# A change to a kernel

A Trainium2 kernel in raw Bass. Each change is traced through the code before it is run; then its result is given, and at the end why.

## The inputs

From the reference program:

~~~python
D_MODEL = 1024
BATCH = 1
SEQ = 512
DEPTH = 2
DEC_BATCH = 8
DEC_SEQ = 1
PAST_LEN = 512
PAGE_SIZE = 128
N_EVEN = (DEPTH + 1) // 2
N_ODD = DEPTH // 2
RMS_EPS = 1e-6
NEG = -1e30
HEAD_DIM = 64
A_HEADS = 8
A_WIDTH = A_HEADS * HEAD_DIM
A_BRANCHES = ((128, 1), (512, 4), (2048, 16))
A_MAX_WINDOW = 2048
A_KEYS = 128
A_BLOCK = 128
POOL_WINDOWS = (2, 4, 8, 16)
POOL_GROUPS = 4
POOL_WIDTH = D_MODEL - A_WIDTH
POOL_GROUP_DIM = POOL_WIDTH // POOL_GROUPS
POOL_HIST = max(POOL_WINDOWS) - 1
EVEN_IN = 3 * A_WIDTH + POOL_WIDTH
EVEN_MIX = A_WIDTH + POOL_WIDTH
GDN_HEADS = 8
GDN_DK = 128
GDN_DV = 128
GDN_QK = GDN_HEADS * GDN_DK
GDN_VW = GDN_HEADS * GDN_DV
GDN_CONV_CH = 2 * GDN_QK + GDN_VW
CONV_WIDTH = 4
GDN_CHUNK = 64
ODD_IN = GDN_CONV_CH + GDN_VW + 2 * GDN_HEADS
FFN_HIDDEN = -(-8 * D_MODEL // (3 * 256)) * 256
kernel_name = 'hybrid_dilated_pool_gdn_decoder_step'
F32 = jnp.float32
~~~

The reference program's inputs, by name, type and shape:

~~~text
x_prompt: float32 [1, 512, 1024]
x_sample: float32 [8, 1, 1024]
state_a_k: float32 [1, 8, 512, 8, 64]
state_a_v: float32 [1, 8, 512, 8, 64]
state_pool: float32 [1, 8, 15, 512]
state_conv: float32 [1, 8, 3, 3072]
state_gdn: float32 [1, 8, 8, 128, 128]
norm_mix: float32 [2, 1024]
norm_ffn: float32 [2, 1024]
w_in_a: float32 [1, 1024, 2048]
w_out_a: float32 [1, 1024, 1024]
w_pool: float32 [1, 4, 128, 128]
pool_scale: float32 [1, 512]
w_in_c: float32 [1, 1024, 4112]
w_conv_c: float32 [1, 4, 3072]
a_log_c: float32 [1, 8]
dt_bias_c: float32 [1, 8]
norm_out_c: float32 [1, 128]
w_out_c: float32 [1, 1024, 1024]
w_ffn_gate: float32 [2, 1024, 2816]
w_ffn_up: float32 [2, 1024, 2816]
w_ffn_down: float32 [2, 2816, 1024]
norm_final: float32 [1024]
~~~

## The kernel

This version passes the check below. Parts that the changes do not touch are left out, as marked.

~~~python
import math
from contextlib import ExitStack
import concourse.bass as bass
import numpy as np
from concourse import mybir
F32 = mybir.dt.float32
F32R = mybir.dt.float32r
ALU = mybir.AluOpType
ACT = mybir.ActivationFunctionType
AX = mybir.AxisListType
P = 128
D_MODEL = 1024
SEQ = 512
NS = 8
T = SEQ + NS
TH = T // 2
KD = D_MODEL // P
HEADS = 8
HD = 64
A_W = HEADS * HD
PAST = 512
POOL_HIST = 15
POOL_WINDOWS = (2, 4, 8, 16)
QB = SEQ // P
# ... lines 25 to 27 left out
GH = 8
CONV = 4
QK = GH * P
SLOT = 2048
LEVELS = (1, 2, 4, 8, 16, 32, 64)
# ... lines 33 to 35 left out
KEYS_B = 96
# ... lines 37 to 40 left out
N_FFN = 2 * FT + KD * len(PARTS)
N_IN_C = N_FFN0 + N_FFN
# ... lines 43 to 47 left out
C_ID = 0
# ... lines 49 to 51 left out
G_LEVEL = 0
# ... lines 53 to 88 left out
def decode_table():
    dist = [PAST - t for t in range(PAST - KEYS_A, PAST)] + [PAST - 4 * r for r in range(KEYS_B)] + [0]
    rows = [[8.0 * (log_count(d) - slope(h) * d) for d in dist] for _ in range(NS) for h in range(HEADS)]
    return np.asarray(rows, np.float32)
def pool_table():
    rows = [[1.0 / min(t + 1, w) for t in range(SEQ)] + [1.0 / w] * NS for w in POOL_WINDOWS]
# ... lines 95 to 101 left out
        self.sem, self.names, self.n = sem, {x: n for n, x in enumerate(names)}, 0
        assert len(self.names) == len(names)
    def at(self, name, turn=0):
        return turn * len(self.names) + self.names[name] + 1
    def all(self, turn=1):
        return turn * len(self.names)
    def done(self, name, instruction):
        assert self.names[name] == self.n % len(self.names), (name, self.n)
        self.n += 1
        instruction.then_inc(self.sem, 1)
def build(nc, a, o):
    ctx = ExitStack()
    with ctx:
        def sem(name):
            return ctx.enter_context(nc.semaphore(name))
# ... lines 117 to 122 stand in the diff
        wconv = sb("wconv", [CONV, 3 * GH])
        rstd = sb("rstd", T)
        ssum = sb("ssum", T)
        sq = sb("sq", [2, T])
# ... lines 127 to 142 left out
        with ExitStack() as s:
# ... lines 144 to 163 left out
            with ExitStack() as s1:
# ... lines 165 to 169 left out
                pooled = sb("pooled", [2, T], F32, s1)
        with ExitStack() as s:
            gate_n = sb("gate_n", T, F32, s)
            gate_s = sb("gate_s", T, F32, s)
# ... lines 174 to 180 stand in the diff
            cprod = sb("cprod", [3 * GH, NS], F32, s)
            rows = sb("rows", T, F32, s)
            acol = sb("acol", 4, F32, s)
            tokcols = sb("tokcols", [QB, 64], F32, s)
# ... lines 185 to 194 left out
            with ExitStack() as s1:
                qn = sb("qn", T, F32, s1)
                kn = sb("kn", T, F32, s1)
                rowsel = sb("rowsel", T, F32, s1)
                gcb = sb("gcb", T, F32, s1)
                egb = sb("egb", T, F32, s1)
                betab = sb("betab", T, F32, s1)
# ... lines 202 to 208 stand in the diff
                    rqk = sb("rqk", [2, T], F32, s2)
                with ExitStack() as s2:
                    lev = sb("lev", [2, QB, P], F32, s2)
                    sb("unused", 2 * (T - SEQ), F32, s2)
                    tinv = sb("tinv", [QB, P], F32, s2)
                    tinvT = sb("tinvT", [QB, P], F32, s2)
                    sb("unused2", 2 * (T - SEQ), F32, s2)
                    qg = sb("qg", T, F32, s2)
                    kbg = sb("kbg", T, F32, s2)
                    attT = sb("attT", [QB, P], F32, s2)
                    vb = sb("vb", [QB, P], F32, s2)
                    kdec = sb("kdec", [QB, P], F32, s2)
                    t_all = sb("t_all", [QB, P], F32, s2)
                    kq = sb("kq", [NS, 2], F32, s2)
                    sm = sb("sm", [7, NS], F32, s2)
                    state = sb("state", P, F32, s2)
# ... lines 225 to 235 stand in the diff
        acc = ctx.enter_context(nc.psum_tensor("acc", [P, 4, 512], F32))
        aux = ctx.enter_context(nc.psum_tensor("aux", [P, 4, 512], F32))
        def halves(x):
# ... lines 239 to 244 stand in the diff
            return acc[:, 2 * slot:2 * slot + 2, 0:TH]
        def auxv(pair):
            return aux[:, 2 * pair:2 * pair + 2, 0:TH]
        def column(tensor, n):
            return tensor[:, n:n + 1] if isinstance(n, int) else tensor[:, bass.ds(n, 1)]
        ident = const[:, C_ID:C_ID + P]
# ... lines 251 to 330 left out
        at = {e: Steps(sem(f"mix_{e}"), n) for e, n in
              {"pe": pe_att, "dve": dve_att, "act": act_att, "pool": pool_att}.items()}
        pre = {e: Steps(sem(f"pre_{e}"), n) for e, n in {
            "pe": ["chist0", "chist1", "ab", "rows_turned"],
# ... lines 335 to 343 stand in the diff
            "act": ["tap_q", "tap_k", "silu_q", "silu_k", "silu_g"],
# ... lines 345 to 357 stand in the diff
            "pe": ["v0", "o0", "s0"] + [f"{x}{c}" for c in range(1, QB) for x in ("ks", "v", "o", "s")] + ["dx", "dqk", "dk_turned", "dv_turned", "osum", "outer"],
            "act": [f"v{c}" for c in range(QB)] + ["oT", "o_sq", "o_ln", "o_rs", "g_hi"],
            "dve": ["s0", "r1", "s1", "r2", "s2", "r3", "s3", "dv", "dqk", "do", "d_rows", "dvexp", "s_new", "on", "og", "g_lo"],
# ... lines 361 to 371 left out
        def _(sp):
# ... lines 373 to 386 left out
            sp.dma_start(o["conv_sample"][0, :, 0:CONV - 2, :], a["state_conv"][0, :, 1:CONV - 1, :]).then_inc(copied, 16)
            def cached(dst, src, b0, signal):
                cache = src[0, b0:b0 + 4].rearrange("b t h d -> t b (h d)")
                sp.dma_start(dst[:, :, 0, :], cache[PAST - KEYS_A:PAST]).then_inc(signal, 16)
                sp.dma_start(dst[0:KEYS_B, :, 1, :], cache[0:PAST - KEYS_A:4]).then_inc(signal, 16)
            def own_row(dst, r, b0, signal):
                for b in range(4):
                    sp.dma_start(dst[KEYS_B:KEYS_B + 1, b, 1, :], z_tok[b0 + b:b0 + b + 1, r, :]).then_inc(signal, 16)
# ... lines 395 to 429 left out
            def turn(it, ahead=None, a_on=True, b_on=True):
# ... lines 431 to 441 left out
                if a_on:
                    sp.wait_ge(a_dve.sem, a_dve.at("z_v", it - 1))
# ... lines 444 to 485 left out
        def _(pe):
# ... lines 487 to 501 left out
            def norm_sum(k):
# ... lines 503 to 505 left out
                mm.then_inc(ss_full, 1)
# ... lines 507 to 524 left out
            U.done("par", nc.tensor.transpose(aux[:, 3, 64:64 + 96], par_rows[0:96, 1], ident[0:96, 0:96]))
# ... lines 526 to 599 left out
            def turn_probs(h, b):
# ... lines 601 to 609 left out
                for k in range(b + 1):
                    tr = nc.tensor.transpose(aux[:, 2, k * P:(k + 1) * P], prob[:, h % 2, off + k * P:off + (k + 1) * P], ident)
                A.done(f"p_turned{h}{b}", tr)
            def weigh(h, b):
# ... lines 614 to 617 left out
                for k in range(b + 1):
                    mm = nc.tensor.matmul(aux[:, 3, b * HD:(b + 1) * HD], probT[:, b % 2, k * P:(k + 1) * P],
                                          v_tok[:, k, h * HD:(h + 1) * HD], start=k == 0, stop=k == b)
                A.done(f"pv{h}{b}", mm)
            def samples(h, b):
# ... lines 623 to 638 left out
                if (h, b) == (7, 0):
                    pe.wait_ge(dve_at.sem, dve_at.at("dec_pT"))
                    pe.wait_ge(cv_in, 96)
                    for sample in range(NS):
# ... lines 643 to 645 left out
                        for t in range(4):
                            c = (t * NS + sample) * 2
                            two = slice(sample * HEADS + 2 * t, sample * HEADS + 2 * t + 2)
                            nc.tensor.matmul(acc[:, 0, c:c + 2], vals[:, sample % 4, 0, t * P:(t + 1) * P], dec_pT[:, 0, two], start=True, stop=False)
                            mm = nc.tensor.matmul(acc[:, 0, c:c + 2], vals[0:KEYS_B + 1, sample % 4, 1, t * P:(t + 1) * P],
                                                  dec_pT[0:KEYS_B + 1, 1, two], start=False, stop=True)
                    A.done("dec_out", mm)
            for h in range(HEADS + 1):
# ... lines 654 to 661 left out
                if h:
                    weigh(h - 1, QB - 1)
                    if h % 2 == 0:
                        t = h // 2 - 1
                        pe.wait_ge(dve_at.sem, dve_at.at(f"o{h - 1}"))
                        for b in range(QB):
                            tr = nc.tensor.transpose(aux[:, 2, b * P:(b + 1) * P], o_tok[:, b], ident)
# ... lines 669 to 674 left out
            R = pre["pe"]
# ... lines 676 to 678 left out
            for half in range(2):
                for t in range(12):
                    tile = 12 * half + t
                    tr = nc.tensor.transpose(aux[:, half, t * 24:(t + 1) * 24], crow[0:24, tile * P:(tile + 1) * P], ident[0:24, 0:24])
                R.done(f"chist{half}", tr)
            pe.wait_ge(pre["dve"].sem, pre["dve"].at("wab_lo"))
            for w, x, part in ((wab_hi, h_hi, 0), (wab_hi, h_lo, 1), (wab_lo, h_hi, 2)):
                pe.wait_ge(h_hi_made, KD * 3)
                pe.wait_ge(h_lo_made, KD * 3)
                for k in range(KD):
                    for b in range(2):
# ... lines 690 to 700 stand in the diff
                    pe.wait_ge(acc_read, n - 1)
                    pe.wait_ge(w_hi_made, n + 1)
                if j == 4:
                    pe.wait_ge(w_lo_made, n + 1)
                w, x = ((w_hi, h_hi), (w_hi, h_lo), (w_lo, h_hi))[j // 2]
                for k in range(4 * (j % 2), 4 * (j % 2) + 4):
                    for b in range(2):
                        last = nc.tensor.matmul(acc[:, 2 * slot + b, 0:TH], w[:, slot, k * P:(k + 1) * P],
# ... lines 709 to 720 stand in the diff
                            wait(gg["dve"], "z_q" if j == 12 else "z_k", it)
                        product_sixth(N_IN_C + 4 * it + j // 6, j // 6 % 2, j % 6)
                def tail_rows(stage, h, name, n, zslot, slot):
                    pe.wait_ge(acc_read, n + 1)
                    stage.done(f"tail_{name}", nc.tensor.transpose(acc[0:11, 2 * slot, TH:TH + P], zc[:, zslot, SEQ:CONV - 1 + T], ident))
                def spread(name, lhs, rhs):
                    for b in range(2):
                        mm = nc.tensor.matmul(aux[:, b, 0:TH], lhs, rhs[:, b * TH:(b + 1) * TH], start=True, stop=True)
                    A.done(name, mm)
                def by_chunk(name, bank, lhs, rhs):
                    for c in range(QB):
                        mm = nc.tensor.matmul(aux[:, bank, c * P:(c + 1) * P], lhs(c), rhs(c), start=True, stop=True)
                    A.done(name, mm)
                def turned(name, bank, src):
                    for c in range(QB):
                        tr = nc.tensor.transpose(aux[:, bank, c * P:(c + 1) * P], src(c), ident)
# ... lines 737 to 757 stand in the diff
                        B.done(f"ks{c}", nc.tensor.matmul(aux[:, 2, 0:P], kbg[:, c * P:(c + 1) * P], state[:], start=True, stop=True))
                def chunk_v(c):
                    if b_on:
# ... lines 761 to 763 left out
                def chunk_o(c):
                    if b_on:
                        wait(gb["act"], f"v{c}", hb)
                        if c:
                            nc.tensor.matmul(aux[:, 3, c * P:(c + 1) * P], state[:], qg[:, c * P:(c + 1) * P], start=True, stop=False)
# ... lines 769 to 777 stand in the diff
                    if b_on:
                        wait(ga["dve"], "attT", hb)
                    spread("gc", delta[0:64, G_HALF + P:G_HALF + 2 * P], rowsel[0:64])
                if b_on:
# ... lines 782 to 785 left out
                if a_on:
                    wait(ga["act"], "egb", ha)
                    spread("beta", delta[0:64, G_HALF:G_HALF + P], rowsel[0:64])
                chunk_o(0)
                weights_product(3)
                if a_on:
                    wait(ga["act"], "sq_q", ha)
# ... lines 793 to 798 stand in the diff
                    spread("ss_k", ones, sqg[:, 1])
                chunk_v(1)
                weights_product(5)
# ... lines 802 to 805 left out
                if a_on:
                    wait(ga["dve"], "kn", ha)
# ... lines 808 to 814 left out
                if a_on:
                    wait(ga["dve"], "one", ha)
# ... lines 817 to 826 left out
                if b_on:
                    pe.wait_ge(s_read, 16 * hb + 16)
                    wait(gb["dve"], f"s{QB - 1}", hb)
                    for b in range(NS):
                        mm = nc.tensor.matmul(aux[:, 2, 2 * b:2 * b + 2], s_in[:, b], kq[:, b], start=True, stop=True)
# ... lines 832 to 845 left out
                if b_on:
                    wait(gb["act"], "o_sq", hb)
                    wait(gb["dve"], "d_rows", hb)
                    for b in range(2):
                        mm = nc.tensor.matmul(auxv(1)[:, b], ones, osq[:, b * TH:(b + 1) * TH], start=True, stop=True)
# ... lines 851 to 853 left out
                if b_on:
                    wait(gb["dve"], "dvexp", hb)
                    wait(gb["act"], "o_ln", hb)
                    for b in range(2):
                        mm = nc.tensor.matmul(aux[:, 2 + b], kv_rows[0:NS, 0], dvexp[0:NS, b], start=True, stop=True)
# ... lines 859 to 871 left out
                if a_on:
                    wait(ga["act"], "silu_v", ha)
# ... lines 874 to 894 left out
            for b in range(QB + 1):
                rows_b = P if b < QB else NS
                pe.wait_ge(fd.sem, fd.at(f"y{KD - 1}") if b < 2 else fd.at(f"y_tok{b - 2}"))
                for m in range(KD):
                    tr = nc.tensor.transpose(acc[0:rows_b, m // 4 + 2 * (b % 2), (m % 4) * P:(m % 4 + 1) * P], y_fin[:, m, b * P:b * P + rows_b], ident)
                Z.done(f"y{b}", tr)
        @block.scalar
        def _(act):
            def convert(n, slot, turn):
                act.wait_ge(w_loaded[slot], 16 * turn + 16)
                if not isinstance(n, int) or n >= 2:
                    act.wait_ge(acc_full, n - 1)
                nc.scalar.activation(w_hi[:, slot], w_raw[:, slot], ACT.Copy).then_inc(w_hi_made, 1)
            def gamma(k, m):
                return column(par, KD * NORM_ROWS[k] + m)
            def norm_tile(k, m, slot, x_sem, x_at):
# ... lines 911 to 914 left out
                if k < 4:
                    nc.scalar.activation(h_hi[:, m], xT[:, m], ACT.Copy, scale=gamma(k, m)).then_inc(h_hi_made, 1)
                nc.scalar.activation(sq[:, slot], xT[:, m], ACT.Square).then_inc(sq_made, 1)
            def norm_factor(k):
                nc.scalar.preload_act_table_set("natural_log_exp_and_others")
                act.wait_ge(ss_full, k + 1)
                nc.scalar.activation(halves(rstd), auxv(0), ACT.Ln, bias=eps_col, scale=1.0 / D_MODEL).then_inc(ln_made, 1)
                act.wait_ge(ln_made, k + 1)
                nc.scalar.activation(rstd[:], rstd[:], ACT.Exp, scale=-0.5).then_inc(rstd_made, 1)
            def ffn(k, base, g_base):
                norm_factor(k)
                nc.scalar.preload_act_table_set("silu_and_others")
                for part, kt in enumerate(PARTS):
                    with act.Fori(0, kt) as i:
# ... lines 929 to 935 left out
                        nc.scalar.activation(g_hi[:, i], gu[:], ACT.Copy).then_inc(g_hi_made, 1)
# ... lines 937 to 961 left out
            act.wait_ge(up["dve"].sem, up["dve"].at("par"))
# ... lines 963 to 1008 left out
            R = pre["act"]
            norm_factor(2)
# ... lines 1011 to 1016 stand in the diff
            R.done("exp_sp", nc.scalar.activation(abt[32:40, 1], abt[32:40, 1], ACT.Exp))
            act.wait_ge(R.sem, R.at("exp_sp"))
            R.done("ln_sp", nc.scalar.activation(abt[32:40, 1], abt[32:40, 1], ACT.Ln, bias=one_col[32:40]))
            R.done("exp_a", nc.scalar.activation(acol[32:40, 2:3], acol[32:40, 0:1], ACT.Exp))
            G, A, B = gg["act"], ga["act"], gb["act"]
            def turn(it, g_on, a_on, b_on):
                ha, hb = it - 1, it - 2
# ... lines 1024 to 1033 stand in the diff
                        if c:
                            wait(gb["pe"], f"s{c - 1}", hb)
                        B.done(f"v{c}", nc.scalar.activation(vnew[:], aux[:, 2, P:2 * P], ACT.Copy))
                def last_tap(stage, name, r, h, zslot, n):
                    act.wait_ge(acc_read, n + 1)
                    apart(act)
                    stage.done(f"tap_{name}", nc.scalar.activation(y[:, r], zc[:, zslot, CONV - 1:], ACT.Copy,
                                                                   scale=column(wconv[:, CONV - 1], r * GH + h)))
                def silu(stage, name, h, out):
# ... lines 1043 to 1055 stand in the diff
                v_new(0)
                if a_on:
                    wait(gg["act"], "silu_k", ha)
                    A.done("sq_q", nc.scalar.activation(sqg[:, 0], y[:, 0], ACT.Square))
# ... lines 1060 to 1069 left out
                    wait(ga["dve"], "edk", ha)
# ... lines 1071 to 1074 left out
                if g_on:
                    convert(n0 + 2, 0, N_IN_C // 2 + 2 * it + 1)
                    if a_on:
                        wait(ga["dve"], "qn", ha)
# ... lines 1079 to 1085 left out
                if g_on:
                    convert(n0 + 3, 1, N_IN_C // 2 + 2 * it + 1)
                    if a_on:
                        wait(ga["dve"], "kn", ha)
                    last_tap(G, "k", 1, it, 1, n0 + 1)
                to_t(2)
# ... lines 1092 to 1117 stand in the diff
                    wait(gb["dve"], "og", hb)
                    apart(act)
                    B.done("g_hi", nc.scalar.activation(g_hi[:, hb], yo[:], ACT.Copy))
                if g_on:
                    act.wait_ge(acc_read, n0 + 3)
# ... lines 1123 to 1138 left out
        def _(dve):
            def convert(n, slot):
                dve.wait_ge(w_hi_made, n + 1)
                nc.vector.tensor_tensor(w_lo[:, slot], w_raw[:, slot], w_hi[:, slot].bitcast(F32), ALU.subtract).then_inc(w_lo_made, 1)
            def norm_tile(k, m, x_sem=None, x_at=None):
# ... lines 1144 to 1146 left out
                nc.vector.scalar_tensor_tensor(h_lo[:, m], xT[:, m], column(par, KD * NORM_ROWS[k] + m), h_hi[:, m].bitcast(F32),
                                               ALU.mult, ALU.subtract).then_inc(h_lo_made, 1)
            def add_to_stream(n, m, slot):
                dve.wait_ge(acc_full, n + 1)
                nc.vector.tensor_tensor(halves(xT[:, m]), accv(slot), halves(xT[:, m]), ALU.add).then_inc(acc_read, 1)
            def scaled(out, n, slot):
                dve.wait_ge(acc_full, n + 1)
                nc.vector.tensor_tensor(halves(out), accv(slot), halves(rstd), ALU.mult).then_inc(acc_read, 1)
            def ffn(k, base, g_base):
                dve.wait_ge(rstd_made, k + 1)
                for part, kt in enumerate(PARTS):
                    with dve.Fori(0, kt) as i:
# ... lines 1159 to 1165 left out
                        nc.vector.tensor_tensor(gu[:], up_n[:], gate_s[:], ALU.mult).then_inc(gu_made, 1)
# ... lines 1167 to 1185 left out
            dve.wait_ge(upe.sem, upe.at("par"))
            U.done("par", nc.vector.tensor_copy(par[:, 0:45], aux[:, 3, 0:45]))
# ... lines 1188 to 1317 left out
            R, ppe, pact, ppool = pre["dve"], pre["pe"], pre["act"], pre["pool"]
            def own(steps, name, turn=0):
                dve.wait_ge(steps.sem, steps.at(name, turn))
            dve.wait_ge(rstd_made, 3)
            own(pact, "wab_hi")
            R.done("wab_lo", nc.vector.tensor_tensor(wab_lo[:], wab_pad[:], wab_hi[:].bitcast(F32), ALU.subtract))
            for half in range(2):
# ... lines 1325 to 1330 stand in the diff
                    own(R, "sum1")
                R.done(f"prod{i}", nc.vector.tensor_tensor(dst[:], chist[:, :, :, i], wconv[:, i].unsqueeze(2).to_broadcast([P, 3 * GH, NS]), ALU.mult))
                if i:
                    own(R, f"prod{i}")
# ... lines 1335 to 1353 left out
            R.done("cum", nc.vector.tensor_tensor_scan(rows[32:40], delta[32:40, G_KEEP:G_KEEP + T], abt[32:40, 0], 0.0, ALU.mult, ALU.add))
            own(ppe, "rows_turned")
            R.done("tokcols", nc.vector.tensor_copy(tokcols[:].rearrange("p c m -> p (c m)"), aux[:, 0, 0:256]))
            G, A, B = gg["dve"], ga["dve"], gb["dve"]
            identity = ident.unsqueeze(1).to_broadcast([P, QB, P])
            def turn(it, g_on, a_on, b_on):
                ha, hb = it - 1, it - 2
                n0 = N_IN_C + 4 * it
                def wait(steps, name, h):
                    dve.wait_ge(steps.sem, steps.at(name, h))
# ... lines 1364 to 1367 left out
                def conv(stage, name, r, h, zslot):
                    wait(ga["act"] if name == "v" else gg["act"], f"tap_{name}", h)
                    for i in range(CONV - 1):
                        stage.done(f"tap_{name}{i}", nc.vector.scalar_tensor_tensor(
                            y[:, r, 0:SEQ], zc[:, zslot, i:i + SEQ], column(wconv[:, i], r * GH + h), y[:, r, 0:SEQ], ALU.mult, ALU.add))
                        wait(stage, f"tap_{name}{i}", h)
                    stage.done(f"tap_{name}3", nc.vector.tensor_tensor(y[:, r, SEQ:T], y[:, r, SEQ:T], cprod[:, r * GH + h], ALU.add))
                def rows_out(stage, name, r, h, slot):
                    wait(ga["pe"] if name == "v" else gg["pe"], f"tail_{name}", h)
                    stage.done(f"z_{name}", nc.vector.tensor_copy(z_rows[0:11, r], acc[0:11, 2 * slot, TH:TH + P]))
# ... lines 1378 to 1388 stand in the diff
                    wait(gb["pe"], f"s{c}", hb)
                    if c == 0:
                        B.done("s0", nc.vector.tensor_copy(state[:], aux[:, 2, 2 * P:3 * P]))
                    else:
                        wait(B, f"s{c - 1}", hb)
                        B.done(f"s{c}", nc.vector.scalar_tensor_tensor(state[:], state[:], sm[:, 6, c:c + 1], aux[:, 2, 2 * P:3 * P], ALU.mult, ALU.add))
                def residue(c):
# ... lines 1396 to 1410 stand in the diff
                if a_on:
                    rows_out(A, "v", 2, ha, 1)
                    wait(ga["act"], "gcb", ha)
                    A.done("diff", nc.vector.tensor_tensor(decay[:], chunks(gcb), chunk_col(32), ALU.subtract))
                    A.done("edk", nc.vector.tensor_tensor(edk[:], chunks(gcb)[:, :, P - 1], tokcols[:, :, bass.ds(32 + ha, 1)].rearrange("p c m -> p (c m)"), ALU.subtract))
# ... lines 1416 to 1418 left out
                    A.done("qn", nc.vector.tensor_tensor(qn[:], y[:, 0], rqk[:, 0], ALU.mult))
                    wait(ga["act"], "rs_k", ha)
                    A.done("kn", nc.vector.tensor_tensor(kn[:], y[:, 1], rqk[:, 1], ALU.mult))
                residue(2)
                if a_on:
                    wait(ga["act"], "decay", ha)
                    A.done("bdecay", nc.vector.scalar_tensor_tensor(bdecay[:].rearrange("p c m -> p (c m)"), betab[:, 0:SEQ], -1.0,
# ... lines 1426 to 1458 stand in the diff
                    B.done("dv", nc.vector.tensor_tensor(sm[:, 2], sm[:, 1], sx[:, :, 0], ALU.subtract))
                    wait(B, "dv", hb)
# ... lines 1461 to 1472 stand in the diff
                    wait(B, "d_rows", hb)
# ... lines 1474 to 1494 stand in the diff
                    wait(ga["pe"], "turn_k", ha)
                    wait(ga["act"], "edk", ha)
                    A.done("kdec", nc.vector.tensor_tensor(kdec[:], blocks(aux[:, 3]), edk[:].unsqueeze(2).to_broadcast([P, QB, P]), ALU.mult))
                    A.done("dkq", nc.vector.tensor_tensor(sm[:, 0], qn[:, SEQ:T], kn[:, SEQ:T], ALU.mult))
                    wait(ga["act"], "silu_v", ha)
                    A.done("dvb", nc.vector.tensor_tensor(sm[:, 1], y[:, 2, SEQ:T], betab[:, SEQ:T], ALU.mult))
# ... lines 1501 to 1506 stand in the diff
                if a_on:
# ... lines 1508 to 1523 stand in the diff
            turn(GH, False, True, True)
            turn(GH + 1, False, False, True)
            with dve.Fori(0, KD // 2) as i:
# ... lines 1527 to 1541 left out
        def _(pool):
            def add_squares(k):
# ... lines 1544 to 1547 left out
                def add(i):
                    for s in range(2):
# ... lines 1550 to 1553 left out
                        nc.gpsimd.tensor_tensor(ssum[:], ssum[:], sq[:, s], ALU.add).then_inc(ss_added, 1)
# ... lines 1555 to 1568 left out
            for g in range(4):
                pool.wait_ge(acc_read, g + 1)
                src = zT[:, 12 + g]
                for n in range(g + 1):
                    dst, s = run[:, n % 2], 1 << n
# ... lines 1574 to 1596 left out
            R = pre["pool"]
# ... lines 1598 to 1601 left out
            pool.dma_start(delta[:], a["delta_table"]).then_inc(delta_in, 16)
# ... lines 1603 to 1607 left out
            pool.wait_ge(acc_read, N_IN_C)
# ... lines 1609 to 1611 left out
            pool.wait_ge(wab_in, 16)
            pool.wait_ge(R.sem, R.at("wab_zero"))
            R.done("wab_pad_b", nc.gpsimd.tensor_copy(wab_pad[:, :, 0:GH], wab_raw[:, :, 0:GH]))
# ... lines 1615 to 1620 stand in the diff
                def wait(steps, name, h):
                    pool.wait_ge(steps.sem, steps.at(name, h))
                def level(n):
                    if a_on:
                        mask = delta[:, G_LEVEL + n * P:G_LEVEL + (n + 1) * P].unsqueeze(1).to_broadcast([P, QB, P])
                        A.done(f"lev{n}", nc.gpsimd.tensor_tensor(lev[:, n % 2], lowT[:], mask, ALU.mult))
                if a_on:
                    if b_on:
                        wait(ga["pe"], "beta", hb)
                    A.done("rowsel", nc.gpsimd.tensor_tensor(rowsel[0:64], rows[0:64], delta[0:64, bass.ds(G_SEL + ha, 1)].to_broadcast([64, T]), ALU.mult))
# ... lines 1631 to 1638 stand in the diff
                    for n in (3, 4):
                        wait(ga["pe"], f"p{n - 2}", ha)
                        level(n)
# ... lines 1642 to 1681 left out
~~~

## The check

Each version is built for the chip and then run in the instruction-level simulator with its race detector on. The run must end, and the outputs must be finite and agree with the reference within bounds. A version can fail by a data race, a semaphore race, a deadlock, NaN or inf, wrong values, a read of memory that it has not written, or a refusal by the build. The simulator fills memory that was never written with NaN and refuses most reads of bytes that still belong to an earlier tile.

## Change 1, to the kernel above

~~~diff
--- before.py
+++ after.py
@@ -117,6 +117,7 @@
         def sb(name, cols, dt=F32, stack=ctx):
             shape = [P, *cols] if isinstance(cols, (list, tuple)) else [P, cols]
             return stack.enter_context(nc.sbuf_tensor(name, shape, dt))
+        NL = len(LEVELS)
         xT = sb("xT", [KD, T])
         const = sb("const", C_END)
         par = sb("par", 48)
@@ -174,7 +175,7 @@
             up_n = sb("up_n", T, F32, s)
             gu = sb("gu", T, F32, s)
         with ExitStack() as s:
-            zc = sb("zc", [2, CONV - 1 + T], F32, s)
+            zc = sb("zc", [3, CONV - 1 + T], F32, s)
             y = sb("y", [3, T], F32, s)
             delta = sb("delta", G_END, F32, s)
             chist = sb("chist", [3 * GH, NS, CONV - 1], F32, s)
@@ -202,7 +203,7 @@
                 decay = sb("decay", [QB, P], F32, s1)
                 bdecay = sb("bdecay", [QB, P], F32, s1)
                 lowT = sb("lowT", [QB, P], F32, s1)
-                ip = sb("ip", [QB, P], F32, s1)
+                ip = sb("ip", [NL - 1, QB, P], F32, s1)
                 edk = sb("edk", QB, F32, s1)
                 with ExitStack() as s2:
                     sqg = sb("sqg", [2, T], F32, s2)
@@ -225,11 +226,10 @@
                     resid = sb("resid", P, F32, s2)
                     vnew = sb("vnew", P, F32, s2)
                     yo = sb("yo", T, F32, s2)
-                    osq = sb("osq", T, F32, s2)
-                    ors = sb("ors", T, F32, s2)
                     s_in = sb("s_in", [NS, P], F32, s2)
                     dvexp = sb("dvexp", [2, SEQ], F32, s2)
                     kv_rows = sb("kv_rows", [2, P], F32, s2)
+        osq, ors = sq[:, 0], sq[:, 1]
         with ExitStack() as s:
             y_fin = sb("y_fin", [KD, T], F32, s)
             y_tok = sb("y_tok", [QB + 1, D_MODEL], F32, s)
@@ -239,6 +239,11 @@
             return x.rearrange("p (b t) -> p b t", b=2)
         def apart(engine):
             engine.nop()
+        def half_cols(x, n, second=False):
+            k = x.rearrange("p c (k two s) -> p (c k) two s", two=2, s=1 << n)
+            return k[:, :, 1 if second else 0, :]
+        def packed(bank, n):
+            return aux[:, bank, 0:SEQ // 2].rearrange("p (k s) -> p k s", s=1 << n)
         def blocks(x):
             return x.rearrange("p (c m) -> p c m", m=P)
         def accv(slot):
@@ -335,9 +340,8 @@
             "act": ["wab_hi", "exp_b", "exp_sp", "ln_sp", "exp_a"],
             "dve": ["wab_lo", "chist0", "chist1", "prod0", "prod1", "sum1", "prod2", "sum2", "ab",
                     "beta1", "beta", "dt", "abs", "sp", "nega", "g", "cum", "tokcols"],
-            "pool": ["zc", "wab_zero", "wab_pad_b", "wab_pad_a", "rows_zero"],
+            "pool": ["zc", "wab_zero", "wab_pad_b", "wab_pad_a", "rows_zero", "ip_ones"],
         }.items()}
-        NL = len(LEVELS)
         taps = lambda r: [f"tap_{r}{i}" for i in range(4)]
         gg = {e: Steps(sem(f"heads_g_{e}"), n) for e, n in {
             "pe": ["tail_q", "tail_k"],
@@ -345,13 +349,13 @@
             "dve": ["z_q"] + taps("q") + ["z_k"] + taps("k"),
         }.items()}
         ga = {e: Steps(sem(f"heads_a_{e}"), n) for e, n in {
-            "pe": ["tail_v", "gc", "beta", "ss_q", "ss_k", "kk", "t_turned", "p1", "t1", "u1", "p2", "t2", "u2", "p3", "t3", "u3",
-                   "p4", "t4", "u4", "p5", "t5", "u5", "turn_k", "p6", "turn_v", "u6", "qk"],
+            "pe": ["gc", "beta", "ss_q", "tail_v", "ss_k", "kk", "t_turned", "p1", "t1", "p2", "u1", "t2", "p3", "u2", "t3",
+                   "p4", "u3", "t4", "p5", "u4", "t5", "turn_k", "p6", "u5", "turn_v", "u6", "qk"],
             "act": ["tap_v", "gcb", "egb", "sq_q", "sq_k", "ln_q", "rs_q", "ln_k", "rs_k", "decay", "edk", "tinv",
-                    "t1", "t2", "t3", "t4", "kq_k", "kq_q", "silu_v", "t5"],
-            "dve": taps("v") + ["betab", "z_v", "diff", "edk", "qn", "kn", "bdecay", "low", "one", "ip1", "u1", "ip2", "u2",
-                                "qg", "kb", "kbg", "ip3", "u3", "ip4", "u4", "ip5", "u5", "kdec", "dkq", "dvb", "keep_k", "keep_e", "keep_c",
-                                "ip6", "vb", "u6", "attT"],
+                    "t1", "t2", "t3", "t4", "silu_v", "t5", "kq_k", "kq_q"],
+            "dve": ["betab", "z_v", "diff", "edk", "qn", "kn", "bdecay", "diag", "low", "one"] + taps("v") + ["ip1", "u1", "ip2", "u2",
+                                "ip3", "u3", "ip4", "qg", "kb", "kbg", "u4", "ip5", "kdec", "dkq", "dvb", "keep_k", "keep_e", "keep_c",
+                                "u5", "ip6", "vb", "t_first", "u6", "attT"],
             "pool": ["rowsel", "mask"] + [f"lev{n}" for n in range(NL)],
         }.items()}
         gb = {e: Steps(sem(f"heads_b_{e}"), n) for e, n in {
@@ -690,11 +694,6 @@
                         mm = nc.tensor.matmul(aux[0:64, 2 + b, 0:TH], w[:, k], x[:, k, b * TH:(b + 1) * TH],
                                               start=part == 0 and k == 0, stop=part == 2 and k == KD - 1)
             R.done("ab", mm)
-            pe.wait_ge(pre["dve"].sem, pre["dve"].at("cum"))
-            for c in range(QB):
-                tr = nc.tensor.transpose(aux[:, 0, c * 64:(c + 1) * 64], rows[0:64, c * P:(c + 1) * P], ident[0:64, 0:64])
-            R.done("rows_turned", tr)
-            pe.wait_ge(pre["dve"].sem, pre["dve"].at("tokcols"))
             G, A, B = gg["pe"], ga["pe"], gb["pe"]
             def product_sixth(n, slot, j):
                 if j == 0:
@@ -709,12 +708,19 @@
                                                 x[:, k, b * TH:(b + 1) * TH], start=j == 0 and k == 0, stop=j == 5 and k == KD - 1)
                 if j == 5:
                     last.then_inc(acc_full, 1)
+            for j in range(12):
+                product_sixth(N_IN_C + j // 6, j // 6, j % 6)
+            pe.wait_ge(pre["dve"].sem, pre["dve"].at("cum"))
+            for c in range(QB):
+                tr = nc.tensor.transpose(aux[:, 0, c * 64:(c + 1) * 64], rows[0:64, c * P:(c + 1) * P], ident[0:64, 0:64])
+            R.done("rows_turned", tr)
+            pe.wait_ge(pre["dve"].sem, pre["dve"].at("tokcols"))
             def turn(it, g_on, a_on, b_on):
                 ha, hb = it - 1, it - 2
                 def wait(steps, name, h):
                     pe.wait_ge(steps.sem, steps.at(name, h))
                 def weights_product(j):
-                    if g_on:
+                    if g_on and (a_on or j >= 12):
                         if j == 6 and a_on:
                             wait(ga["dve"], "z_v", ha)
                         if j in (12, 18):
@@ -737,21 +743,29 @@
                     A.done(name, tr)
                 def cols(x):
                     return lambda c: x[:, c * P:(c + 1) * P]
+                def by_half(name, bank, n, lhs, x, second=False):
+                    for c in range(QB):
+                        mm = nc.tensor.matmul(aux[:, bank, c * P // 2:(c + 1) * P // 2].rearrange("p (k s) -> p k s", s=1 << n), lhs(c),
+                                              half_cols(x[:, c:c + 1], n, second), start=True, stop=True)
+                    A.done(name, mm)
                 def level_p(n):
                     if not a_on:
                         return
                     wait(ga["act"], "tinv" if n == 1 else f"t{n - 1}", ha)
+                    wait(ga["pool"], f"lev{n}", ha)
+                    by_half(f"p{n}", 0, n, lambda c: lev[:, n % 2, c], tinv)
                     if n > 1:
-                        wait(ga["dve"], f"u{n - 1}", ha)
-                    wait(ga["pool"], f"lev{n}", ha)
-                    by_chunk(f"p{n}", 0, lambda c: lev[:, n % 2, c], lambda c: tinv[:, c])
+                        turned(f"u{n - 1}", 1, lambda c: tinv[:, c])
                 def level_t(n):
                     if not a_on:
                         return
                     wait(ga["dve"], f"ip{n}", ha)
+                    if n > 1:
+                        wait(ga["dve"], f"u{n - 1}", ha)
                     if n < NL - 1:
-                        by_chunk(f"t{n}", 1, lambda c: tinvT[:, c], lambda c: ip[:, c])
-                    by_chunk(f"u{n}", 0, lambda c: ip[:, c], lambda c: tinvT[:, c])
+                        by_half(f"t{n}", 1, n, lambda c: tinvT[:, c], ip[:, n - 1])
+                    else:
+                        by_half(f"u{n}", 0, n, lambda c: ip[:, n - 1, c], tinvT, True)
                 def chunk_k(c):
                     if b_on:
                         wait(gb["dve"], f"s{c - 1}", hb)
@@ -769,9 +783,6 @@
                         B.done(f"o{c}", nc.tensor.matmul(aux[:, 3, c * P:(c + 1) * P], vnew[:], attT[:, c], start=c == 0, stop=True))
                         B.done(f"s{c}", nc.tensor.matmul(aux[:, 2, 2 * P:3 * P], kdec[:, c], vnew[:], start=True, stop=True))
                 weights_product(0)
-                if a_on:
-                    wait(gg["dve"], "z_k", ha)
-                    tail_rows(A, ha, "v", N_IN_C + 4 * ha + 3, 0, 1)
                 weights_product(1)
                 if a_on:
                     wait(ga["pool"], "rowsel", ha)
@@ -793,6 +804,9 @@
                     wait(ga["dve"], "betab", ha)
                     spread("ss_q", ones, sqg[:, 0])
                 chunk_k(1)
+                if a_on:
+                    wait(gg["dve"], "z_k", ha)
+                    tail_rows(A, ha, "v", N_IN_C + 4 * ha + 3, 2, 1)
                 weights_product(4)
                 if a_on:
                     wait(ga["act"], "ln_q", ha)
@@ -1011,6 +1025,7 @@
             pre_dve = pre["dve"]
             act.wait_ge(pre["pool"].sem, pre["pool"].at("wab_pad_a"))
             R.done("wab_hi", nc.scalar.activation(wab_hi[:], wab_pad[:], ACT.Copy))
+            convert(N_IN_C + 1, 1, N_IN_C // 2)
             act.wait_ge(pre_dve.sem, pre_dve.at("ab"))
             R.done("exp_b", nc.scalar.activation(abt[0:8, 0], ab[0:8], ACT.Exp, scale=-1.0))
             act.wait_ge(pre_dve.sem, pre_dve.at("abs"))
@@ -1024,10 +1039,13 @@
                 n0 = N_IN_C + 4 * it
                 def wait(steps, name, h):
                     act.wait_ge(steps.sem, steps.at(name, h))
-                def to_t(n, dst="t"):
+                def to_t(n):
                     if a_on:
                         wait(ga["pe"], "t_turned" if n == 0 else f"t{n}", ha)
-                        A.done("tinv" if n == 0 else f"t{n}", nc.scalar.activation(tinv[:].rearrange("p c m -> p (c m)"), aux[:, 1], ACT.Copy))
+                        if n == 0:
+                            A.done("tinv", nc.scalar.activation(tinv[:].rearrange("p c m -> p (c m)"), aux[:, 1], ACT.Copy))
+                        else:
+                            A.done(f"t{n}", nc.scalar.activation(half_cols(tinv, n), packed(1, n), ACT.Copy))
                 def v_new(c):
                     if b_on:
                         wait(gb["pe"], f"v{c}", hb)
@@ -1043,13 +1061,13 @@
                     wait(ga["dve"] if name == "v" else gg["dve"], f"tap_{name}3", h)
                     stage.done(f"silu_{name}", nc.scalar.activation(out, out, ACT.Silu))
                 nc.scalar.preload_act_table_set("natural_log_exp_and_others")
-                if g_on:
+                if g_on and a_on:
                     convert(n0 + 1, 1, N_IN_C // 2 + 2 * it)
                 if a_on:
                     if b_on:
                         wait(ga["pe"], "turn_v", hb)
                         wait(ga["dve"], "dvb", hb)
-                    last_tap(A, "v", 2, ha, 0, n0 - 1)
+                    last_tap(A, "v", 2, ha, 2, n0 - 1)
                     wait(ga["pe"], "gc", ha)
                     A.done("gcb", nc.scalar.activation(halves(gcb), auxv(0), ACT.Copy))
                     A.done("egb", nc.scalar.activation(halves(egb), auxv(0), ACT.Exp))
@@ -1092,26 +1110,27 @@
                 if b_on:
                     wait(B, "oT", hb)
                     wait(gb["dve"], "do", hb)
-                    B.done("o_sq", nc.scalar.activation(osq[:], yo[:], ACT.Square))
+                    B.done("o_sq", nc.scalar.activation(osq, yo[:], ACT.Square))
                 to_t(3)
                 if b_on:
                     wait(gb["pe"], "osum", hb)
                     B.done("o_ln", nc.scalar.activation(halves(ors), auxv(1), ACT.Ln, bias=eps_col, scale=1.0 / P))
                     wait(B, "o_ln", hb)
-                    B.done("o_rs", nc.scalar.activation(ors[:], ors[:], ACT.Exp, scale=-0.5))
+                    B.done("o_rs", nc.scalar.activation(ors, ors, ACT.Exp, scale=-0.5))
                 to_t(4)
                 nc.scalar.preload_act_table_set("silu_and_others")
+                if a_on:
+                    silu(A, "v", ha, y[:, 2])
+                if g_on:
+                    silu(G, "q", it, y[:, 0])
+                    silu(G, "k", it, y[:, 1])
+                to_t(5)
                 if a_on:
                     wait(ga["dve"], "kbg", ha)
                     if b_on:
                         wait(gb["pe"], "dx", hb)
                     A.done("kq_k", nc.scalar.activation(kq[:, :, 0], kbg[:, SEQ:T], ACT.Copy))
                     A.done("kq_q", nc.scalar.activation(kq[:, :, 1], qg[:, SEQ:T], ACT.Copy))
-                    silu(A, "v", ha, y[:, 2])
-                if g_on:
-                    silu(G, "q", it, y[:, 0])
-                    silu(G, "k", it, y[:, 1])
-                to_t(5)
                 if g_on:
                     convert(n0 + 4, 0, N_IN_C // 2 + 2 * it + 2)
                 if b_on:
@@ -1325,6 +1344,7 @@
                 own(ppe, f"chist{half}")
                 R.done(f"chist{half}", nc.vector.tensor_copy(chist[:, 12 * half:12 * half + 12].rearrange("p t b i -> p (t b i)"), aux[:, half, 0:288]))
             own(R, "chist1")
+            convert(N_IN_C + 1, 1)
             for i in range(CONV - 1):
                 dst = cprod if i == 0 else ctmp
                 if i == 2:
@@ -1378,11 +1398,21 @@
                 def one_plus_p(n):
                     if a_on:
                         wait(ga["pe"], f"p{n}", ha)
-                        A.done(f"ip{n}", nc.vector.tensor_tensor(ip[:], blocks(aux[:, 0]), identity, ALU.add))
+                        one = ident.rearrange("p (k two s) -> p k two s", two=2, s=1 << n)[:, :, 0, :]
+                        k = P // (2 << n)
+                        A.done(f"ip{n}", nc.vector.tensor_tensor(
+                            half_cols(ip[:, n - 1], n).rearrange("p (c k) s -> p c k s", c=QB), packed(0, n).rearrange("p (c k) s -> p c k s", c=QB),
+                            one.unsqueeze(1).to_broadcast([P, QB, k, 1 << n]), ALU.add))
                 def to_tT(n):
                     if a_on:
+                        if n == NL - 1:
+                            wait(A, f"u{n - 1}", ha)
+                            A.done("t_first", nc.vector.tensor_copy(half_cols(t_all, n), half_cols(tinvT, n)))
                         wait(ga["pe"], f"u{n}", ha)
-                        A.done(f"u{n}", nc.vector.tensor_copy((t_all if n == NL - 1 else tinvT)[:].rearrange("p c m -> p (c m)"), aux[:, 0]))
+                        if n == NL - 1:
+                            A.done(f"u{n}", nc.vector.tensor_copy(half_cols(t_all, n, True), packed(0, n)))
+                        else:
+                            A.done(f"u{n}", nc.vector.tensor_copy(tinvT[:], blocks(aux[:, 1])))
                 def new_state(c):
                     if not b_on:
                         return
@@ -1396,15 +1426,15 @@
                     if b_on:
                         wait(gb["pe"], f"ks{c}", hb)
                         B.done(f"r{c}", nc.vector.tensor_tensor(resid[:], vb[:, c], aux[:, 2, 0:P], ALU.subtract))
-                if g_on:
+                if a_on:
+                    if b_on:
+                        wait(ga["pe"], "tail_v", hb)
+                        wait(ga["act"], "tap_v", hb)
+                    scaled(zc[:, 2, CONV - 1:], n0 - 1, 1)
+                if g_on and a_on:
                     convert(n0 + 1, 1)
-                if a_on:
-                    wait(gg["pe"], "tail_q", ha)
-                    wait(gg["act"], "tap_q", ha)
-                    scaled(zc[:, 0, CONV - 1:], n0 - 1, 1)
                 new_state(0)
                 if a_on:
-                    conv(A, "v", 2, ha, 0)
                     wait(ga["pe"], "beta", ha)
                     A.done("betab", nc.vector.tensor_copy(halves(betab), auxv(0)))
                 residue(1)
@@ -1426,33 +1456,34 @@
                                                                     decay[:].rearrange("p c m -> p (c m)"), ALU.mult, ALU.mult))
                 if g_on:
                     if a_on:
-                        wait(ga["pe"], "tail_v", ha)
+                        wait(gg["pe"], "tail_q", ha)
+                        wait(gg["act"], "tap_q", ha)
                     scaled(zc[:, 0, CONV - 1:], n0, 0)
                 if a_on:
                     wait(A, "bdecay", ha)
                     wait(ga["pe"], "kk", ha)
+                    wait(ga["pool"], "lev0", ha)
+                    A.done("diag", nc.vector.tensor_tensor(tinvT[:], blocks(aux[:, 0]), lev[:, 0], ALU.mult))
                     A.done("low", nc.vector.tensor_tensor(lowT[:], blocks(aux[:, 0]), bdecay[:], ALU.mult))
+                    A.done("one", nc.vector.tensor_tensor(tinvT[:], tinvT[:], identity, ALU.add))
                 new_state(2)
                 if g_on:
                     convert(n0 + 2, 0)
-                if a_on:
-                    wait(ga["pool"], "lev0", ha)
-                    A.done("one", nc.vector.tensor_tensor(tinvT[:], lev[:, 0], identity, ALU.add))
                 residue(3)
+                if a_on:
+                    conv(A, "v", 2, ha, 2)
+                one_plus_p(1)
                 if g_on:
                     if a_on:
                         dve.wait_ge(zr_stored, 32 * it)
                     rows_out(G, "q", 0, it, 0)
+                new_state(3)
+                if g_on:
                     conv(G, "q", 0, it, 0)
-                one_plus_p(1)
-                new_state(3)
                 to_tT(1)
                 one_plus_p(2)
                 if g_on:
                     scaled(zc[:, 1, CONV - 1:], n0 + 1, 1)
-                to_tT(2)
-                if g_on:
-                    convert(n0 + 3, 1)
                 if b_on:
                     wait(gb["pe"], "dk_turned", hb)
                     sx = aux[:, 2, 0:2 * NS].rearrange("p (b r) -> p b r", r=2)
@@ -1461,12 +1492,11 @@
                     B.done("dqk", nc.vector.tensor_tensor(sm[:, 3], sm[:, 2], aux[:, 2, 2 * NS:3 * NS], ALU.mult))
                     wait(B, "dqk", hb)
                     B.done("do", nc.vector.tensor_tensor(yo[:, SEQ:T], sm[:, 3], sx[:, :, 1], ALU.add))
-                if a_on:
-                    A.done("qg", nc.vector.tensor_tensor(qg[:], qn[:], egb[:], ALU.mult))
-                    A.done("kb", nc.vector.tensor_tensor(kbg[:], kn[:], betab[:], ALU.mult))
-                    wait(A, "kb", ha)
-                    A.done("kbg", nc.vector.tensor_tensor(kbg[:], kbg[:], egb[:], ALU.mult))
+                to_tT(2)
                 one_plus_p(3)
+                if g_on:
+                    convert(n0 + 3, 1)
+                    rows_out(G, "k", 1, it, 1)
                 if b_on:
                     wait(gb["pe"], "dv_turned", hb)
                     B.done("d_rows", nc.vector.tensor_copy(kv_rows[0:NS].rearrange("p r m -> p (r m)"), aux[0:NS, 2, P:3 * P]))
@@ -1474,21 +1504,24 @@
                     B.done("dvexp", nc.vector.tensor_tensor(dvexp[0:NS].rearrange("p a (c m) -> p (a c) m", m=P), kv_rows[0:NS, 1].unsqueeze(1).to_broadcast([NS, NS, P]),
                                                             ident[0:NS, 0:NS].unsqueeze(2).to_broadcast([NS, NS, P]), ALU.mult))
                 to_tT(3)
+                one_plus_p(4)
                 if g_on:
-                    rows_out(G, "k", 1, it, 1)
                     conv(G, "k", 1, it, 1)
-                one_plus_p(4)
-                to_tT(4)
+                if a_on:
+                    A.done("qg", nc.vector.tensor_tensor(qg[:], qn[:], egb[:], ALU.mult))
+                    A.done("kb", nc.vector.tensor_tensor(kbg[:], kn[:], betab[:], ALU.mult))
+                    wait(A, "kb", ha)
+                    A.done("kbg", nc.vector.tensor_tensor(kbg[:], kbg[:], egb[:], ALU.mult))
                 if b_on:
                     wait(gb["pe"], "outer", hb)
                     wait(gb["pool"], "s_decayed", hb)
                     B.done("s_new", nc.vector.tensor_tensor(s_in[:].rearrange("p b m -> p (b m)"), s_in[:].rearrange("p b m -> p (b m)"),
                                                             aux[:, 2:4].rearrange("p a t -> p (a t)"), ALU.add))
+                to_tT(4)
                 one_plus_p(5)
-                to_tT(5)
                 if b_on:
                     wait(gb["act"], "o_rs", hb)
-                    B.done("on", nc.vector.scalar_tensor_tensor(yo[:], yo[:], par[:, 44:45], ors[:], ALU.mult, ALU.mult))
+                    B.done("on", nc.vector.scalar_tensor_tensor(yo[:], yo[:], par[:, 44:45], ors, ALU.mult, ALU.mult))
                     wait(B, "on", hb)
                     B.done("og", nc.vector.tensor_tensor(yo[:], yo[:], gateT[:, hb], ALU.mult))
                 if a_on:
@@ -1501,6 +1534,7 @@
                     A.done("keep_k", nc.vector.tensor_copy(sm[:, 4], kn[:, SEQ:T]))
                     A.done("keep_e", nc.vector.tensor_copy(sm[:, 5], egb[:, SEQ:T]))
                     A.done("keep_c", nc.vector.tensor_copy(sm[:, 6, 0:QB], chunks(egb)[:, :, P - 1]))
+                to_tT(5)
                 one_plus_p(6)
                 if g_on:
                     scaled(gateT[:, it], n0 + 2, 0)
@@ -1508,16 +1542,17 @@
                     wait(ga["pe"], "turn_v", ha)
                     A.done("vb", nc.vector.tensor_tensor(vb[:], blocks(aux[:, 2]), chunk_col(0), ALU.mult))
                 to_tT(6)
+                if a_on:
+                    wait(ga["pe"], "qk", ha)
+                    A.done("attT", nc.vector.tensor_tensor(attT[:], blocks(aux[:, 1]), decay[:], ALU.mult))
                 if g_on:
                     convert(n0 + 4, 0)
-                if a_on:
-                    wait(ga["pe"], "qk", ha)
-                    A.done("attT", nc.vector.tensor_tensor(attT[:], blocks(aux[:, 1]), decay[:], ALU.mult))
                 if b_on:
                     wait(gb["act"], "g_hi", hb)
                     B.done("g_lo", nc.vector.tensor_tensor(g_lo[:, hb], yo[:], g_hi[:, hb].bitcast(F32), ALU.subtract))
                     dve.wait_ge(st_stored, 16 * (it - 1))
             turn(0, True, False, False)
+            own(ppool, "ip_ones")
             turn(1, True, True, False)
             with dve.Fori(2, GH) as it:
                 turn(it, True, True, True)
@@ -1615,6 +1650,7 @@
             R.done("wab_pad_a", nc.gpsimd.tensor_copy(wab_pad[:, :, 32:32 + GH], wab_raw[:, :, GH:2 * GH]))
             R.done("rows_zero", nc.gpsimd.memset(rows[:], 0.0))
             pool.wait_ge(pre["dve"].sem, pre["dve"].all())
+            R.done("ip_ones", nc.gpsimd.tensor_copy(ip[:].rearrange("p n c m -> p (n c) m"), ident.unsqueeze(1).to_broadcast([P, (NL - 1) * QB, P])))
             A, B = ga["pool"], gb["pool"]
             def turn(it, a_on, b_on):
                 ha, hb = it - 1, it - 2
@@ -1631,8 +1667,10 @@
                     wait(ga["dve"], "diff", ha)
                     tri = delta[:, G_TRI:G_TRI + P].unsqueeze(1).to_broadcast([P, QB, P])
                     A.done("mask", nc.gpsimd.tensor_tensor(decay[:], decay[:], tri, ALU.add))
+                    wait(ga["dve"], "bdecay", ha)
+                    mask0 = delta[:, G_LEVEL:G_LEVEL + P].unsqueeze(1).to_broadcast([P, QB, P])
+                    A.done("lev0", nc.gpsimd.tensor_tensor(lev[:, 0], bdecay[:], mask0, ALU.mult))
                     wait(ga["dve"], "low", ha)
-                    level(0)
                     level(1)
                     wait(ga["dve"], "one", ha)
                     level(2)
~~~

### Trace

1. The hunks in order.
- `NL` moves up.
- `zc` goes from two slots to three.
- `ip` goes from one [QB, P] matrix to `NL - 1` = 6 of them.
- `osq` and `ors` become `sq[:, 0]` and `sq[:, 1]`.
- `half_cols` and `packed` are new views, of SBUF matrices and of `aux` columns 0..255.
- The `pre` pool list gains `ip_ones`. The `ga` lists for pe, act and dve are reordered and gain `diag` and `t_first`.
- PE issues twelve product sixths before `rows_turned`. `by_half` replaces `by_chunk` in the levels, and u1..u5 become transposes into bank 1. `tail_v` moves later and reads slot 2.
- ACT converts `N_IN_C + 1` early, `to_t` writes half columns, `kq_*` comes after t5, and `tap_v` reads slot 2.
- DVE makes the early convert. `ip{n}`, `u{n}`, `scaled` for v, `diag`/`low`/`one`, the v taps, `qg`/`kbg` and `attT` are changed or moved.
- Pool writes `ip_ones` and makes `lev0` from `bdecay`.

2. Space. `ip` adds 5 × 2048 = 10240 bytes and `zc` adds 523 × 4 = 2092. `osq` and `ors` free 2 × 520 × 4 = 4160. The net is +8172 bytes a partition. Several declarations are left out, so no total can be formed and this stays open.

3. Views. With n=1, s=2: `half_cols(tinv, 1)` splits 128 columns into 32 × 2 × 2, and with four chunks it gives [P, 128, 2]. `packed(1, 1)` gives 256/2 = 128 groups of 2, the same shape. With n=3, s=8: 4 × 8 = 32 groups of 8 against 256/8 = 32. With n=6, s=64: 4 groups of 64 against 4. The merge of c and k is uniform, because k·2s = 128. `by_half` writes 64 fp32 columns a chunk, 256 in all, inside one bank. `one_plus_p` has free dims c, k, s, and 3-D patterns carry these. It has one PSUM input, as VectorE permits.

4. Is the halved algebra right? p = L·tinv at level n has nonzero columns only in the first half of each 2s block. The second-half columns of I + p are identity columns. Each level has its own `ip[:, n - 1]`, preset by `ip_ones`, and only first halves are rewritten. So t{n} changes only the first-half columns of `tinv`, which is what ACT writes. For n=6, the transpose changes only second-half columns: `u6` supplies them and `t_first` copies the rest. The values agree.

5. Who orders `ip_ones`? Pool writes it after `pre["dve"].all()`. DVE does `own(ppool, "ip_ones")` before turn 1, and PE reads `ip` only after `ip1`. That closes the new buffer's first read. Earlier owners of those SBUF bytes are left out.

6. Step order. PE yields gc, beta, ss_q, tail_v, ss_k, kk, t_turned, p1, t1, p2, u1, t2, and so on to p6, u5, then u6. The list agrees. DVE yields bdecay, diag, low, one, four taps, ip1, u1, ip2, u2, ip3, u3, ip4, qg, kb, kbg, u4, ip5, kdec.. keep_c, u5, ip6, vb, t_first, u6, attT. That agrees. ACT has t4, silu_v, t5, kq_k, kq_q, which also agrees.

7. Banks 0 and 1 in the levels. p2 goes to bank 0 after `level_t(1)` waited for `ip1`, so DVE has read p1. u1 goes to bank 1 after the wait for ACT `t1`, so t1 has been read. t2 writes bank 1 after `wait(ga["dve"], "u1")`. u6 writes bank 0 after ip6. These orders are complete. DVE overwrites `tinvT` only after PE u{n}, which follows the t{n} matmuls in program order.

8. Could the reorder deadlock? DVE u4 waits for PE u4, issued after p5, which needs ACT t4. ACT reaches t4 after `o_rs`. ACT t5 stands after silu_k, which needs DVE tap_k3, placed before ip5. DVE `dvb` needs silu_v, and ACT issues that before t5. DVE u5 needs PE u5, after p6, after ACT t5, after PE t5, after DVE ip5, and ip5 stands above u5. No cycle is seen.

9. `zc` slot 2. `scaled(zc[:, 2, ...])` waits for the previous head's `tail_v` and `tap_v`. The v taps on DVE wait for this head's ACT `tap_v`, and that follows the acc_read count. This is ordered.

10. `osq`/`ors` in `sq`. PE `osum` reads slot 0 and ACT waits for it. DVE `on` reads slot 1 and ACT later waits for `og`. A later norm on ACT therefore writes after both reads. Nothing new is exposed.

11. Now `lev0`. Pool waits for DVE `bdecay` and writes `lev[:, 0]`. DVE waits for pool `lev0` before `diag`. Pool `level(2)` rewrites slot 0 only after `one`, so the read by `diag` is past. The `lev` side is ordered.

12. What orders `tinvT` between `diag` and `one`? The lines are `A.done("diag", ...tensor_tensor(tinvT[:], blocks(aux[:, 0]), lev[:, 0], ALU.mult))`, then `low` writing `lowT`, then `A.done("one", ...tensor_tensor(tinvT[:], tinvT[:], identity, ALU.add))`. For ha = 0, `diag` is step 8 of the DVE list, `low` step 9 and `one` step 10. The last waits before `one` are for `bdecay` (step 7), for PE `kk` and for pool `lev0`. All of them stand before `diag` and none implies that it completed. So `one` reads and rewrites bytes that `diag` writes with no semaphore between.

13. Does the queue order close it? The Trainium skill's Vector engine page says the DRAIN does not make a same-engine read after write safe. It also reports that one intervening DVE op removed the stale read in its measurement, so silicon may well give right values thanks to `low`. That is a timing effect, not a completion wait. A race detector looks for an ordering edge.

14. How does the surrounding code treat this case? `t_first` has `wait(A, f"u{n - 1}", ha)` although ip6 and vb stand between. ACT has `wait(gg["act"], "silu_k", ha)` before `sq_q` with tap_v, gcb and egb between. `kb` to `kbg`, `on` to `og` and every v tap have waits too. The removed version had `wait(ga["pool"], "lev0", ha)` before `one`, and Pool came after `low` there, so DVE's own write was covered. The new code moved that wait ahead of `diag`. The gap recurs for every head, from turn 1 on, on every schedule.

15. Weighing. Values, step order, levels and banks hold. The unordered pair is the write of `tinvT` by `diag` and its read and rewrite by `one`, both on DVE with only `low` between. It would be reported at the first head, ahead of any output comparison. What remains uncertain is whether the detector credits the intervening op, and the uncounted space. The forecast is a data race.

Verdict before the run: it fails with a data race (chance of passing: 20 in 100).

### Result

The version failed with a data race.

~~~text
RaceCondition: Single-core race (core 0)
READ(tinvT) without proper synchronization with prior op WRITE(tinvT) which is DVE instruction #514, but this READ is only synchronized with DVE instructions through #512.
Prior Instruction I-8044 : DVE TensorTensor wait:S[heads_a_pool]>=3 out=[dt.float32@tinvT_set:[[512, 128], [1, 512]]] in=[dt.float32@aux_set:[[2048, 128], [1, 512]], dt.float32@lev_set:[[1024, 128], [1, 512]]] op=AluOpType.mult  update:S[heads_a_dve]++1
Current Instruction I-8046 : DVE TensorTensor out=[dt.float32@tinvT_set:[[512, 128], [1, 512]]] in=[dt.float32@tinvT_set:[[512, 128], [1, 512]], dt.float32@const_set:[[259, 128], [0, 4], [1, 128]]] op=AluOpType.add  update:S[heads_a_dve]++1
~~~

## Trying a fix

Steps 12 to 14 found it. DVE #514, I-8044, is `diag`: it waits for `heads_a_pool` at 3, `lev0`, and writes `tinvT`. I-8046 is `one`, which reads `tinvT` with no wait and is ordered only through #512. `one` needs a wait for `diag`.

~~~diff
--- before.py
+++ after.py
@@ -1466,4 +1466,5 @@
                     A.done("diag", nc.vector.tensor_tensor(tinvT[:], blocks(aux[:, 0]), lev[:, 0], ALU.mult))
                     A.done("low", nc.vector.tensor_tensor(lowT[:], blocks(aux[:, 0]), bdecay[:], ALU.mult))
+                    wait(A, "diag", ha)
                     A.done("one", nc.vector.tensor_tensor(tinvT[:], tinvT[:], identity, ALU.add))
                 new_state(2)
~~~

`diag` signals on completion, and `one` now waits for that count, so both the read and the rewrite of `tinvT` are ordered. `low` may still run between them. No step is added, so every list keeps its count, and `diag` waits for nothing that follows it, so no cycle arises. The risk is a second fault hidden by the early stop: the half-column writes of `t_first` and `u6`, the reused `sq`, or wrong values from the presets in `ip`. Chance of passing: 82 in 100.

The patched version passed the check.

The run confirms that the one added wait orders the write and the read of `tinvT`; it does not test a chip, as the patched version was not run on one. The patch cures the fault. All of the change's other lines stay, `low` still stands between the two, and only DVE's early issue past an unfinished `diag` is given up. The risks that the forecast named did not show.

## Why change 1 failed

The rule that decides the case comes from the message: on DVE, issue order alone does not count as synchronization for a later read. Before the change, `one` read `lev[:, 0]`, which Pool had written and for which it waited, and only wrote `tinvT`, so no DVE result passed between two instructions here.

For a chip, the Trainium skill's Vector engine page says the DRAIN does not make a same-engine read after write safe, but that one intervening DVE op removed the stale reads measured on trn2. With `low` between, stale data is unlikely. The message and that measurement differ here, and this kernel was not run on a chip.

The trace in hindsight. The forecast was right. Step 12 decided it, and its positions 7 to 10 recount correctly. Step 13 rightly set the measured effect of an intervening op apart from a completion wait.

The result settles step 15's doubt: the detector does not credit an intervening DVE instruction. It also settles that step 2's growth fits, since the program was built and ran, though it gives no total. The growth recounts as 10240 + 2092 − 4160 = 8172 bytes. The pass of the patched version supports steps 3 to 11 in the simulator. Steps 2 and 5 left points resting on omitted declarations.

To carry over. When one DVE instruction is split into two that pass a value through a buffer, check that a wait that covers the first one's completion, on its own step or on a step that can only come after it, or an explicit drain stands before the second. Waits placed before the first, or an unrelated instruction between them, give the race detector no order.
